# A change to a kernel

A Trainium2 kernel in raw Bass. Each change is traced through the code before it is run; then its result is given, and at the end why.

## The inputs

From the reference program:

~~~python
D_MODEL = 1024
BATCH = 1
SEQ = 1024
DEPTH = 1
EXPAND = 2
D_INNER = EXPAND * D_MODEL
D_CONV = D_INNER // 2
D_RET = D_INNER - D_CONV
RET_HEADS = 4
RET_QK_DIM = 256
RET_V_DIM = D_RET // RET_HEADS
CONV_WIDTH = 31
CHUNK = 128
ROPE_BASE = 10000.0
NORM_EPS = 1e-6
N_IN = 3 * D_CONV + 2 * RET_HEADS * RET_QK_DIM + 2 * D_RET
_first_inputs = first_inputs
_narrow_inputs = first_inputs
CHUNK_2 = 64
D_MIX = D_MODEL
HEAD_DIM = 64
GROUP_W = D_MIX // 4
A_GROUPS = GROUP_W // HEAD_DIM
A_BLOCK = 128
B_HEADS = GROUP_W // HEAD_DIM
B_PREV_CHUNKS = 8
B_BAND = (B_PREV_CHUNKS + 1) * CHUNK_2
REL_CLIP = 128
C_HEADS = GROUP_W // HEAD_DIM
IDX_HEADS = 8
IDX_DIM = 64
TOPK_MAX = 256
Q_BLOCK = 128
T5_BUCKETS = 32
T5_MAX_DIST = 128
N_MEM = 256
M_HEADS = GROUP_W // HEAD_DIM
DEEPNORM_ALPHA = (2 * DEPTH) ** 0.25
DEEPNORM_BETA = (8 * DEPTH) ** -0.25
LN_EPS = 1e-5
D_IN = sum(SPLITS)
_first_inputs_2 = second_inputs
_narrow_inputs_2 = second_inputs
CHUNK_3 = 64
D_FF = 2816
def setup_inputs(seed=0):
    out = dict(first_inputs(seed))
    for name, value in second_inputs(seed + 1).items():
        if name != "x":
            out[name + "_2"] = value
    for name, value in third_inputs(seed + 2).items():
        if name != "x":
            out[name + "_3"] = value
    return out
def setup_inputs(seed=0):
    import zlib
    import numpy as np
    out = dict(_drawn_inputs(seed))
    spreads = {}
    factors = {}
    for name, (base, spread) in spreads.items():
        noise = np.random.default_rng([zlib.crc32(name.encode()), seed]).standard_normal(out[name].shape)
        drawn = base * np.exp(spread * noise) if base else spread * noise
        out[name] = __import__('jax').numpy.asarray(drawn.astype(out[name].dtype))
    for name, factor in factors.items():
        out[name] = (out[name] * factor).astype(out[name].dtype)
    return out
~~~

## The kernel

This version passes the check below. Parts that the changes do not touch are left out, as marked.

~~~python
from contextlib import ExitStack
import numpy as np
import concourse.bass as bass
from concourse import mybir
F32 = mybir.dt.float32
F32R = mybir.dt.float32r
I32 = mybir.dt.int32
ACT = mybir.ActivationFunctionType
ALU = mybir.AluOpType
AXX = mybir.AxisListType.X
P = 128
S = 1024
D = 1024
KT = D // P
TT = S // P
# ... lines 16 to 56 left out
def build(nc, a, out):
# ... lines 58 to 70 left out
    with top:
# ... lines 72 to 969 left out
        ch_hi, ch_lo, ch_mm, ch_out, h2_lo_ok = (sem(x) for x in ("ch_hi", "ch_lo", "ch_mm", "ch_out", "h2_lo_ok"))
# ... lines 971 to 1195 left out
                    if j == 1:
                        out_lows(dve, at0 + 7)
                dve.wait_ge(sd_ok, g + 1)
                nc.vector.reciprocal(rv1, sd2).then_inc(rv_ok, 1)
                dve.wait_ge(rv_ok, g + 1)
                for j, t in enumerate(tokens):
                    finish(j, t)
                    out_lows(dve, at0 + 8 + j)
            for t in O_GROUPS[-1]:
                low_part(t)
        row2 = at(148, "row2", [P, TT, N_R2])
        kmT = at(172.25, "kmT", [P, 2, MEM])
        vm = at(174.25, "vm", [P, 2, MEM])
        b_row = at(16, "b_row", [1, N_R2])
        tie = at(16, "tie", [P, S])
        counted = at(13, "counted", [P, 2, S], mybir.dt.uint8)
        iws = at(205, "iws", [P, TT, 8])
        small3 = at(205.25, "small3", [P, 80])
        top_i = at(15.5, "top_i", [P, 3, 6], I32)
        top_f = at(15.625, "top_f", [P, 2, 6])
        def chan(name, i=0):
            return T2[name][0] + i
        def chan_at(o):
            if chan("iq") <= o < chan("mq"):
                return 84 + 4 * (o - chan("iq"))
            return 100 if o == chan("ik") else 20 + 4 * (o - chan("mq")) if o >= chan("mq") else 84 + 4 * o
        chT = [at(chan_at(o), f"ch{o}", [P, S]) for o in range(25)]
        relu = at(104, "relu", [P, 2, S])
        mem_sb = at(84, "mem_sb", [P, 2, D])
        memT = at(92, "memT", [P, KT, MEM])
        w_km = at(100, "w_km", [P, 2, D])
        w_vm = at(108, "w_vm", [P, KT, MEM])
        NR0 = 384
        def row_buffers(n):
            width = N_R2 - NR0 if n else NR0
            return (at(116 + KT * width / 256, f"row_hi{n}", [P, KT, width], F32R),
                    at(116, f"row_raw{n}", [P, KT, width]), at(116, f"row_lo{n}", [P, KT, width], F32R))
        w_row = [row_buffers(n) for n in range(2)]
        SC_AT = {t: sum((u + 1) * P for u in range(2, t)) for t in range(2, TT)}
        choice = at(184.5, "choice", [P, sum((u + 1) * P for u in range(2, TT))])
        ch_raw = [wt[:, 0, :, :], wt[:, 1, :, :], at(201, "ch_raw", [P, KT, P])[:]]
        ch_part_lo = [at(kb, f"ch_lo{i}", [P, KT, P], F32R) for i, kb in enumerate((5, 9, 201))]
        ch_part_hi = [at(kb, f"ch_hi{i}", [P, KT, P], F32R) for i, kb in enumerate((177, 104, 108, 176.5, 180.5))]
        mem_in, kv_mm, kv_ok, memT_mm, memT_ok = (sem("mem_in"), sem("kv_mm"), sem("kv_ok"), sem("memT_mm"),
                                                  sem("memT_ok"))
        b_in, wr_in, row_hi, row_lo, row_mm, row_ok, bq_ok, iws_ok = (sem(x) for x in (
            "b_in", "wr_in", "row_hi", "row_lo", "row_mm", "row_ok", "bq_ok", "iws_ok"))
        lg_mm, relu_ok, acc_ok = sem("lg_mm"), sem("relu_ok"), sem("acc_ok")
        corner_set, counts_ok, step_ok, cand_ok, thr_ok, tie_step = (sem("top_" + x) for x in (
            "corner", "counts", "step", "cand", "thr", "tie"))
        QB = [chan("bq"), chan("bq", 1), chan("cq"), chan("cq", 1), chan("mq"), chan("mq", 1)] + \
            [chan("iq", i) for i in range(4)]
        logits = [(t, g) for t in range(2, TT) for g in range(8)]
        groups = [("iq", 4, ACT.Identity, 0.125), ("ik", 1, ACT.Identity, 1.0), ("cg", 2, ACT.Silu, 1.0),
                  ("a_u", 2, ACT.Gelu_apprx_tanh, 1.0), ("a_g", 2, ACT.Silu, 1.0), ("bq", 2, ACT.Identity, 0.125),
# ... lines 1251 to 1256 stand in the diff
        mixedT = at(52, "mixedT", [P, KT, S])
        wsT = at(136, "wsT", [P, HEADS, P])
        a_row = at(138, "a_row", [1, HEADS * P])
        a_g_bc = at(132, "a_g_bc", [P, MEM])
        a_b_bc = at(133, "a_b_bc", [P, MEM])
        a_in, a_gelu, a_sd, a_mv, a_v_ok, a_mm, a_own, ws_ok, a_mul, a_mixed = (sem(x) for x in (
            "a_in", "a_gelu", "a_sd", "a_mv", "a_v_ok", "a_mm", "a_own", "ws_ok", "a_mul", "a_mixed"))
        st6a = small3[:, 0:48].rearrange("p (t s) -> p t s", s=6)
        mva = small3[:, 48:64].rearrange("p (t s) -> p t s", s=2)
        sda, rva = small3[:, 64:72], small3[:, 72:80]
        def ch_hi_of(n):
            return ch_part_hi[n if n < 3 else 3 if n % 2 == 0 else 4]
        def channel_weights(sp, n):
            if n >= 3:
                sp.wait_ge(ch_mm, n - 2)
            sp.dma_start(ch_raw[n % 3], a["w_ch2"][channels[n][0], :, :].rearrange("p (k c) -> p k c", k=KT))\
                .then_inc(ch_w[n % 3], 16)
        def channel_high(act, n):
            act.wait_ge(ch_w[n % 3], 16 * (n // 3 + 1))
            if n >= 3:
                act.wait_ge(ch_mm, max(1, n - 1))
            nc.scalar.activation(ch_hi_of(n)[:], ch_raw[n % 3], ACT.Copy).then_inc(ch_hi, 1)
        def channel_step(pe, n, i):
            h, k = divmod(i, KT)
            if i == 0:
                pe.wait_ge(ch_lo, n + 1)
                used = [m for m in range(n) if CH_PAIR[m] == CH_PAIR[n]]
                if used:
                    pe.wait_ge(ch_out, used[-1] + 1)
            last = products(pair[CH_PAIR[n]][:, h, :], [ch_hi_of(n)[:, k, :], ch_part_lo[n % 3][:, k, :]],
                            [x[:, k, h * HALF:(h + 1) * HALF] for x in h2_parts], k, KT)
            if i == 2 * KT - 1:
                last.then_inc(ch_mm, 1)
        def channel(pe, n, h):
            for k in range(KT):
                channel_step(pe, n, h * KT + k)
        def mix_sync(sp):
            for n in range(3, 8):
                channel_weights(sp, n)
            sp.wait_ge(row_mm, TT)
            sp.dma_start(w_row[0][1][:], a["w_row2"][:, :, 0:NR0]).then_inc(wr_in, 16)
            channel_weights(sp, 8)
            channel_weights(sp, 9)
            sp.wait_ge(relu_ok, len(logits))
            sp.wait_ge(acc_ok, len(logits))
            sp.dma_start(mem_sb[:], a["mem"].rearrange("(m p) d -> p m d", p=P)).then_inc(mem_in, 16)
            sp.dma_start(w_km[:], a["w_km"].rearrange("o p k -> p o k")).then_inc(mem_in, 16)
            sp.dma_start(w_vm[:], a["w_vm"]).then_inc(mem_in, 16)
            sp.wait_ge(row_mm, 2 * TT)
            sp.dma_start(a_g_bc[:], bcast(a["a_ln_g"], 0, MEM)).then_inc(a_in, 16)
            sp.dma_start(a_b_bc[:], bcast(a["a_ln_b"], 0, MEM)).then_inc(a_in, 16)
            sp.dma_start(wsT[:], a["a_wsT"]).then_inc(a_in, 16)
            sp.dma_start(a_row[:], a["a_bs"]).then_inc(a_in, 16)
            for n in range(10, N_CH):
                channel_weights(sp, n)
        def mix_gpsimd(pool):
            for n in range(N_CH):
                pool.wait_ge(ch_hi, n + 1)
                nc.gpsimd.tensor_tensor(ch_part_lo[n % 3][:], ch_raw[n % 3], ch_hi_of(n)[:].bitcast(F32),
                                        ALU.subtract).then_inc(ch_lo, 1)
            pool.wait_ge(ch_mm, N_CH)
            for c in range(2):
                pool.wait_ge(a_mul, c + 1)
                nc.gpsimd.tensor_tensor(mixedT[:, c, :], chT[chan("a_u", c)][:], chT[chan("a_g", c)][:],
                                        ALU.mult).then_inc(a_mixed, 1)
        def row_bank(j):
            return pair[3 * (j % 4 // 2)][:, j % 2, :]
        def row_columns(n):
            return (NR0, N_R2) if n else (0, NR0)
        def mix_tensor(pe):
            def row_projection(step, n):
                c0, c1 = row_columns(n)
                pe.wait_ge(row_lo, step + 1)
                pe.wait_ge(b_in, 16)
                for t in range(TT):
                    j = step * TT + t
                    if t >= 4:
                        pe.wait_ge(row_ok, j - 3)
                    bank = row_bank(j)[:, 0:c1 - c0]
                    for k in range(KT):
                        products(bank, [x[:, k, t * P:(t + 1) * P] for x in h2_parts],
                                 [w_row[n][i][:, k, :] for i in (0, 2)], k, KT, last=False)
                    nc.tensor.matmul(bank, ones_row[:], b_row[:, c0:c1], start=False, stop=True).then_inc(row_mm, 1)
            for n in (3, 4):
                for h in range(2):
                    channel(pe, n, h)
            pe.wait_ge(ch_out, 3)
            row_projection(0, 1)
# ... lines 1345 to 1350 stand in the diff
                    pe.wait_ge(relu_ok, n - 1)
                for c0 in range(0, (t + 1) * P, HALF):
                    w = min(HALF, (t + 1) * P - c0)
                    for r in (0, 64):
                        last = nc.tensor.matmul(pair[(n + r // 64) % 3][:, c0 // HALF, 0:w],
                                                chT[chan("iq", g // 2)][r:r + 64, t * P:(t + 1) * P],
# ... lines 1357 to 1363 stand in the diff
            pe.wait_ge(ch_out, 7)
            row_projection(1, 0)
            pe.wait_ge(mem_in, 48)
            for m in range(2):
                for k in range(KT):
                    last = nc.tensor.transpose(pair[1 + m][:, k // 4, k % 4 * P:(k % 4 + 1) * P],
                                               mem_sb[:, m, k * P:(k + 1) * P], ident[:])
                last.then_inc(memT_mm, 1)
            pe.wait_ge(memT_ok, 2)
            for o in range(2):
                for k in range(KT):
                    last = nc.tensor.matmul(pair[1][:, o, 0:MEM], w_km[:, o, k * P:(k + 1) * P], memT[:, k, :],
                                            start=(k == 0), stop=(k == KT - 1))
                last.then_inc(kv_mm, 1)
            for m in range(2):
                for k in range(KT):
                    last = nc.tensor.matmul(pair[2][:, m, 0:MEM], memT[:, k, m * P:(m + 1) * P], w_vm[:, k, :],
                                            start=(k == 0), stop=(k == KT - 1))
                last.then_inc(kv_mm, 1)
            pe.wait_ge(row_ok, 2 * TT)
            for n in range(7, SGU_AT):
                if n == 9:
                    pe.wait_ge(kv_ok, 4)
                for h in range(2):
                    channel(pe, n, h)
            pe.wait_ge(ws_ok, 1)
            pe.wait_ge(ch_out, 18)
            for c in range(2):
                for half in range(2):
                    for i in range(2):
                        g = 2 * c + i
                        nc.tensor.matmul(pair[c][64 * i:64 * i + 64, half, :], ones_row[:, 0:64],
                                         a_row[:, g * P:(g + 1) * P].rearrange("p (o s) -> p o s", o=1).broadcast_to(
                                             [1, 4, P]), start=True, stop=False)
                for t in range(TT):
                    pe.wait_ge(a_v_ok, t + 1)
                    for i in range(2):
                        g = 2 * c + i
                        last = nc.tensor.matmul(pair[c][64 * i:64 * i + 64, t // 4, t % 4 * P:(t % 4 + 1) * P],
                                                row2[:, t, g * 64:(g + 1) * 64], wsT[:, g, :], start=False,
                                                stop=(t % 4 == 3))
                last.then_inc(a_mm, 1)
            for n in range(SGU_AT, N_CH):
                if n in (LATE, LATE + 1):
                    pe.wait_ge(a_mul, n - LATE + 1)
                for h in range(2):
                    channel(pe, n, h)
        def mix_scalar(act):
            def row_high(step, n):
                act.wait_ge(wr_in, 16 * (step + 1))
                nc.scalar.activation(w_row[n][0][:], w_row[n][1][:], ACT.Copy).then_inc(row_hi, 1)
            def evacuate(n):
                o, func, scale = channels[n]
                act.wait_ge(ch_mm, n + 1)
                nc.scalar.activation(chT[o][:], flat(pair[CH_PAIR[n]]), func, bias=col("b_in_2", o),
                                     scale=scale).then_inc(ch_out, 1)
            def row_evacuation(step, n):
                c0, c1 = row_columns(n)
                for t in range(TT):
                    j = step * TT + t
                    act.wait_ge(row_mm, j + 1)
                    nc.scalar.activation(row2[:, t, c0:c1], row_bank(j)[:, 0:c1 - c0], ACT.Copy).then_inc(row_ok, 1)
            act.wait_ge(h_ok, TT)
            row_high(0, 1)
            act.wait_ge(bq_ok, 1)
            for n in range(5):
                act.wait_ge(ch_mm, n + 1)
                if n == 0:
                    channel_high(act, 3)
                    channel_high(act, 4)
                if n >= 3:
                    channel_high(act, n + 2)
                evacuate(n)
            act.wait_ge(h2_out[0], 48)
            act.wait_ge(h2_out[1], 48)
            row_evacuation(0, 1)
            for n, (t, g) in enumerate(logits):
                act.wait_ge(lg_mm, n + 1)
                if n >= 2:
                    act.wait_ge(acc_ok, n - 1)
                w = (t + 1) * P
# ... lines 1445 to 1451 stand in the diff
            act.wait_ge(ch_mm, 7)
            channel_high(act, 8)
            evacuate(6)
            row_evacuation(1, 0)
            act.wait_ge(row_ok, 2 * TT)
            nc.scalar.activation(row2[:, :, 0:MEM], row2[:, :, 0:MEM], ACT.Gelu_apprx_tanh).then_inc(a_gelu, 1)
            for m in range(2):
                act.wait_ge(memT_mm, m + 1)
                nc.scalar.activation(memT[:, :, m * P:(m + 1) * P],
                                     flat(pair[1 + m]).rearrange("p (k s) -> p k s", s=P), ACT.Copy).then_inc(memT_ok, 1)
            for i in range(4):
                act.wait_ge(kv_mm, i + 1)
                nc.scalar.activation((kmT if i < 2 else vm)[:, i % 2, :], pair[1 + i // 2][:, i % 2, 0:MEM],
                                     ACT.Copy).then_inc(kv_ok, 1)
            for n in range(7, N_CH):
                act.wait_ge(ch_mm, n + 1)
                if n + 2 < N_CH:
                    channel_high(act, n + 2)
                if n < LATE:
                    evacuate(n)
                if n == 12:
                    act.wait_ge(a_mv, 1)
                    nc.scalar.activation(sda, mva[:, :, 1], ACT.Sqrt, bias=eps5[:]).then_inc(a_sd, 1)
            for n in range(LATE, N_CH):
                evacuate(n)
        def mix_vector(dve):
            chain = Count(dve, a_own)
            def row_low(step, n):
                dve.wait_ge(row_hi, step + 1)
                nc.vector.tensor_tensor(w_row[n][2][:], w_row[n][1][:], w_row[n][0][:].bitcast(F32),
                                        ALU.subtract).then_inc(row_lo, 1)
            def gate_statistics():
                dve.wait_ge(a_gelu, 1)
                for t in range(TT):
                    chain.mark(nc.vector.bn_stats(st6a[:, t, :], row2[:, t, 0:MEM]))
                chain.settle()
                for t in range(TT):
                    last = nc.vector.bn_aggr(mva[:, t, :], st6a[:, t, :])
                last.then_inc(a_mv, 1)
                dve.wait_ge(a_in, 64)
                nc.vector.memset(wsT[64:128, :, 0:64], 0.0).then_inc(ws_ok, 1)
                dve.wait_ge(a_mv, 1)
                for t in range(TT):
                    chain.mark(nc.vector.scalar_tensor_tensor(row2[:, t, 0:MEM], row2[:, t, 0:MEM], mva[:, t, 0:1],
                                                              a_g_bc[:], ALU.subtract, ALU.mult))
            def gate_norm():
                dve.wait_ge(a_sd, 1)
                chain.mark(nc.vector.reciprocal(rva, sda))
                chain.settle()
                for t in range(TT):
                    nc.vector.scalar_tensor_tensor(row2[:, t, 0:MEM], row2[:, t, 0:MEM], rva[:, t:t + 1], a_b_bc[:],
                                                   ALU.mult, ALU.add).then_inc(a_v_ok, 1)
            def gate_product(c):
                dve.wait_ge(a_mm, c + 1)
                dve.wait_ge(ch_out, 9)
# ... lines 1507 to 1516 left out
            for n, o in enumerate(QB):
                last = nc.vector.tensor_scalar(col("b_in_2", o), col("b_in_2", o), 0.125, None, ALU.mult)
            last.then_inc(bq_ok, 1)
            row_low(0, 1)
            dve.wait_ge(row_ok, TT)
            nc.vector.tensor_scalar(iws[:], row2[:, :, R2["iw"][0]:N_R2], float(8 ** -0.5), None,
                                    ALU.mult).then_inc(iws_ok, 1)
            dve.wait_ge(iws_ok, 1)
            for n, (t, g) in enumerate(logits):
                w = (t + 1) * P
                sc = scores(t)
                dve.wait_ge(relu_ok, n + 1)
                if g == 0:
                    nc.vector.tensor_scalar(sc, relu[:, n % 2, 0:w], iws[:, t, g:g + 1], None,
                                            ALU.mult).then_inc(acc_ok, 1)
                else:
                    dve.wait_ge(acc_ok, n)
                    nc.vector.scalar_tensor_tensor(sc, relu[:, n % 2, 0:w], iws[:, t, g:g + 1], sc, ALU.mult,
                                                   ALU.add).then_inc(acc_ok, 1)
                if n == 18:
                    row_low(1, 0)
            dve.wait_ge(acc_ok, len(logits))
            for t in range(2, TT):
                last = nc.vector.memset(choice[0:64, SC_AT[t] + t * P + 64:SC_AT[t] + (t + 1) * P], 0.98 * LOWEST)
            last.then_inc(corner_set, 1)
            dve.wait_ge(corner_set, 1)
            found, room = top_f[:, 0, :], top_f[:, 1, :]
            thr, cand, step = top_i[:, 0, :], top_i[:, 1, :], top_i[:, 2, :]
            for t in range(2, TT):
                count(0, t, 0.0, ALU.is_ge)
            dve.wait_ge(counts_ok, 6)
            nc.vector.tensor_scalar(thr, found, TOPK - 0.5, 1.0, ALU.is_ge, ALU.subtract).then_inc(thr_ok, 1)
            dve.wait_ge(thr_ok, 1)
            nc.vector.tensor_scalar(cand, thr, 1 << 30, None, ALU.bitwise_xor).then_inc(cand_ok, 1)
            for n in range(31):
                bit = 30 - n
                dve.wait_ge(cand_ok, n + 1)
                for t in range(2, TT):
                    count(n + 1, t, cand[:, t - 2:t - 1].bitcast(F32), ALU.is_ge)
                dve.wait_ge(counts_ok, 6 * (n + 2))
                nc.vector.tensor_scalar(step, found, TOPK - 0.5, float(1 << bit), ALU.is_ge, ALU.mult).then_inc(step_ok, 1)
                dve.wait_ge(step_ok, n + 1)
                dve.wait_ge(thr_ok, n + 1)
                if bit:
                    nc.vector.scalar_tensor_tensor(cand, thr, 1 << (bit - 1), step, ALU.bitwise_xor,
                                                   ALU.bitwise_xor).then_inc(cand_ok, 1)
                nc.vector.tensor_tensor(thr, thr, step, ALU.bitwise_xor).then_inc(thr_ok, 1)
                if n == 8:
                    gate_statistics()
                if n == 12:
                    gate_norm()
                if n in (26, 28):
                    gate_product((n - 26) // 2)
            dve.wait_ge(thr_ok, 32)
            for t in range(2, TT):
# ... lines 1572 to 1577 stand in the diff
            least, room = top_i[:, 0, t - 2:t - 1].bitcast(F32), top_f[:, 1, t - 2:t - 1]
            dve.wait_ge(tie_step, n + 1)
            if i == 0:
                nc.vector.tensor_scalar(x, sc, least, None, ALU.is_equal).then_inc(tie_step, 1)
            elif i == 1:
                nc.vector.tensor_tensor_scan(out=x, data0=ones_col[:].broadcast_to([P, (t + 1) * P]), data1=x, initial=0.0,
                                             op0=ALU.mult, op1=ALU.add).then_inc(tie_step, 1)
            elif i == 2:
                nc.vector.tensor_scalar(x, x, room, None, ALU.is_le).then_inc(tie_step, 1)
            elif i == 3:
                nc.vector.scalar_tensor_tensor(x, sc, least, x, ALU.is_ge, ALU.mult).then_inc(tie_step, 1)
            elif i == 4:
                nc.vector.scalar_tensor_tensor(sc, sc, least, x, ALU.is_gt, ALU.max).then_inc(tie_step, 1)
            else:
                nc.vector.tensor_scalar(sc, sc, 1.0, -NEG, ALU.subtract, ALU.mult).then_inc(tie_step, 1)
        bias_b = [at(201, "bias_b0", [P, 2, BAND]), at(46, "bias_b1", [P, 2, BAND])]
        t5 = at(84, "t5", [P, HEADS, S])
        w_o2 = at(116, "w_o2", [P, KT, D])
        small_x = at(177, "small_x", [P, 32])
        nmax, sums, mx, rsum = small_x[:, 0:4], small_x[:, 4:12], small_x[:, 12:16], small_x[:, 16:24]
        sums_rep = at(178, "sums_rep", [P, 2, 2, 64])
        gated_rep = at(179, "gated_rep", [P, 2, P])
        def chan_keys(name):
            return lambda h: chT[chan(name, h // 2)][64 * (h % 2):64 * (h % 2) + 64, :]
        def row_values(name):
            at0 = R2[name][0]
            return lambda kt, h: row2[:, kt, at0 + h * 64:at0 + (h + 1) * 64]
        s_x, pt_x = at(36, "s_x", [P, 4, BAND]), at(5, "pt_x", [P, 4, BAND])
        s_c, pt_c = at(100, "s_c", [P, 4, S]), at(20, "pt_c", [P, 4, S])
        group_m = {"q": chan("mq"), "gate": chan("mg"), "out": 6, "span": lambda t: (0, 2), "bias": None, "mask": None,
                   "keys": lambda h: kmT[64 * (h % 2):64 * (h % 2) + 64, h // 2, :],
                   "v": lambda kt, h: vm[:, kt, h * 64:(h + 1) * 64], "s": s_x, "pt": pt_x}
        group_b = {"q": chan("bq"), "gate": chan("bg"), "out": 2, "span": lambda t: (max(0, t - 4), min(t + 1, 5)),
                   "bias": lambda h, t, w: bias_b[h // 2][:, h % 2, BAND - w:BAND], "mask": lambda t: None,
                   "keys": chan_keys("bk"), "v": row_values("bv"), "s": s_x, "pt": pt_x}
        group_c = {"q": chan("cq"), "gate": chan("cg"), "out": 4, "span": lambda t: (0, t + 1),
                   "bias": lambda h, t, w: t5[:, h, S - w:S],
                   "mask": lambda t: choice[:, SC_AT[t]:SC_AT[t] + (t + 1) * P] if t >= 2 else None,
                   "keys": chan_keys("ck"), "v": row_values("cv"), "s": s_c, "pt": pt_c}
        at_items = [(g, t, p) for g in (group_m, group_b, group_c) for t in range(TT) for p in range(2)]
        N_ITEMS, FIRST_B, FIRST_C = len(at_items), 2 * TT, 4 * TT
        def width(n):
            return at_items[n][0]["span"](at_items[n][1])[1] * P
        units = []
        last_unit = []
        for n in range(N_ITEMS):
            tiles = width(n) // P
            for hh in range(2):
                units += [(n, hh, k0, min(4, tiles - k0)) for k0 in range(0, tiles, 4)]
            last_unit.append(len(units))
        units_of = [[u for u in range(len(units)) if units[u][0] == n] for n in range(N_ITEMS)]
        t_bank = [pair[2][:, 0, :], pair[2][:, 1, :]]
        biased = [0]
        for n in range(N_ITEMS):
            biased.append(biased[-1] + (2 if at_items[n][0]["bias"] else 0))
        at_bias = [sem(f"at_bias{i}") for i in range(2)]
        at_c, atsc_mm, drained, maxed, sc_max, ex_ok = (sem("at_" + x) for x in (
            "t5", "sc", "drained", "maxed", "max", "exp"))
        attr_mm, pt_ok, pv_mm, inv_sums, rs_ok, rep_ok, mixed_ok, corner_ok = (sem("at_" + x) for x in (
            "tr", "pt", "pv", "inv", "rs", "rep", "mixed", "corner"))
        wo2_early = sem("wo2_early")
        def o_slot(m):
# ... lines 1640 to 1646 stand in the diff
            return (n % 2,)
        def free_when(n):
            users = [m for m in range(n) if set(score_banks(m)) & set(score_banks(n))]
            return users[-1] if users else None
        def score_view(n, hh):
            b = score_banks(n)
            return flat(pair[hh])[:, b[0] * HALF:b[0] * HALF + width(n)]
        def attend_sync(sp):
            sp.wait_ge(ch_mm, N_CH)
            sp.dma_start(bias_b[1][:], a["bias_b"][:, 2:4, :]).then_inc(at_bias[1], 16)
            sp.dma_start(bias_b[0][:], a["bias_b"][:, 0:2, :]).then_inc(at_bias[0], 16)
            sp.wait_ge(a_mixed, 2)
            sp.dma_start(t5[:], a["bias_c"]).then_inc(at_c, 16)
            sp.wait_ge(mixed_ok, FIRST_C)
            for k in range(2):
                sp.dma_start(w_o2[:, k, :], a["w_out2"][:, k, :]).then_inc(wo2_early, 16)
        def attend_tensor(pe):
            def scores(n):
                g, t, p = at_items[n]
                first, _ = g["span"](t)
                before = free_when(n)
                if before is not None:
                    if at_items[before][0]["bias"]:
                        pe.wait_ge(drained, biased[before + 1])
                    else:
                        pe.wait_ge(ex_ok, 2 * before + 2)
                for c0 in range(0, width(n), HALF):
                    w = min(HALF, width(n) - c0)
                    for hh in range(2):
                        r = 64 * hh
                        last = nc.tensor.matmul(pair[hh][:, score_banks(n)[c0 // HALF], 0:w],
                                                chT[g["q"] + p][r:r + 64, t * P:(t + 1) * P],
                                                g["keys"](2 * p + hh)[:, first * P + c0:first * P + c0 + w],
                                                start=True, stop=True)
                        if c0 + w == width(n):
                            last.then_inc(atsc_mm, 1)
            def transposes(n):
                for u in units_of[n]:
                    _, hh, k0, count = units[u]
                    pe.wait_ge(ex_ok, 2 * n + hh + 1)
                    if u >= 2:
                        pe.wait_ge(pt_ok, u - 1)
                    for k in range(count):
                        last = nc.tensor.transpose(t_bank[u % 2][:, k * P:(k + 1) * P],
                                                   at_items[n][0]["s"][:, n % 2 * 2 + hh, (k0 + k) * P:(k0 + k + 1) * P],
                                                   ident[:])
                    last.then_inc(attr_mm, 1)
            def values(n):
                g, t, p = at_items[n]
                first, tiles = g["span"](t)
                pe.wait_ge(pt_ok, last_unit[n])
                if n >= 2:
                    pe.wait_ge(mixed_ok, n - 1)
                for k in range(tiles):
                    for hh in range(2):
                        last = nc.tensor.matmul(o_slot(n)[64 * hh:64 * hh + 64, :], g["v"](first + k, 2 * p + hh),
                                                g["pt"][:, n % 2 * 2 + hh, k * P:(k + 1) * P],
                                                start=(k == 0), stop=(k == tiles - 1))
# ... lines 1705 to 1714 stand in the diff
                    values(n - 2)
        def attend_scalar(act):
            def exponent(n, hh):
                g, t, p = at_items[n]
                s_ = g["s"][:, n % 2 * 2 + hh, 0:width(n)]
                act.wait_ge(sc_max, 2 * n + hh + 1)
                if g["bias"] is None and n >= 2:
                    act.wait_ge(attr_mm, last_unit[n - 2])
                nc.scalar.activation(s_, s_ if g["bias"] else score_view(n, hh), ACT.Exp,
                                     bias=nmax[:, n % 2 * 2 + hh:n % 2 * 2 + hh + 1],
                                     accum_out=sums[:, n % 4 * 2 + hh:n % 4 * 2 + hh + 1]).then_inc(ex_ok, 1)
            def copies(n, hh):
                for u in units_of[n]:
                    _, h_, k0, count = units[u]
                    if h_ != hh:
                        continue
                    act.wait_ge(attr_mm, u + 1)
                    if n >= 2:
                        act.wait_ge(pv_mm, n - 1)
                    nc.scalar.activation(at_items[n][0]["pt"][:, n % 2 * 2 + hh, k0 * P:(k0 + count) * P],
                                         t_bank[u % 2][:, 0:count * P], ACT.Copy).then_inc(pt_ok, 1)
            for n in range(N_ITEMS + 1):
                for hh in range(2):
                    if n >= 1:
                        copies(n - 1, hh)
                    if n < N_ITEMS:
                        exponent(n, hh)
        def attend_vector(dve):
            def maxima(n, hh):
                g, t, p = at_items[n]
                w, i = width(n), n % 2 * 2 + hh
                s_, p_, m_ = g["s"][:, i, 0:w], score_view(n, hh), mx[:, i:i + 1]
                dve.wait_ge(atsc_mm, 2 * n + hh + 1)
# ... lines 1748 to 1754 stand in the diff
                    bias, mask = g["bias"](2 * p + hh, t, w), g["mask"](t)
# ... lines 1756 to 1762 stand in the diff
                        dve.wait_ge(drained, biased[n] + hh + 1)
# ... lines 1764 to 1771 stand in the diff
                    dve.wait_ge(pv_mm, n - 1)
                at0 = n % 4 * 2
                nc.vector.reciprocal(rsum[:, at0:at0 + 2], sums[:, at0:at0 + 2]).then_inc(inv_sums, 1)
                dve.wait_ge(inv_sums, n + 1)
                nc.vector.tensor_copy(sums_rep[:, n % 2, :, :], rsum[:, at0:at0 + 2].rearrange(
                    "p (h o) -> p h o", o=1).broadcast_to([P, 2, 64])).then_inc(rs_ok, 1)
            def mix(n):
                g, t, p = at_items[n]
                tok = slice(t * P, (t + 1) * P)
                dve.wait_ge(pv_mm, n + 1)
                nc.vector.tensor_tensor(gated_rep[:, n % 2, :], rep_slot(n), chT[g["gate"] + p][:, tok],
                                        ALU.mult).then_inc(rep_ok, 1)
                dve.wait_ge(rep_ok, n + 1)
                nc.vector.tensor_tensor(mixedT[:, g["out"] + p, tok], o_slot(n), gated_rep[:, n % 2, :],
                                        ALU.mult).then_inc(mixed_ok, 1)
            for n in range(N_ITEMS + 3):
                if n == FIRST_B:
                    for i, b in enumerate(bias_b):
                        dve.wait_ge(at_bias[i], 16)
                        nc.vector.memset(b[0:64, :, BAND - 64:BAND], NEG)
                        nc.vector.memset(b[64:128, :, 0:64], NEG).then_inc(corner_ok, 1)
                    dve.wait_ge(corner_ok, 2)
                if n == FIRST_C:
                    dve.wait_ge(at_c, 16)
                    nc.vector.memset(t5[0:64, :, S - 64:S], NEG).then_inc(corner_ok, 1)
                    dve.wait_ge(corner_ok, 3)
                if n < N_ITEMS:
                    maxima(n, 0)
                if 0 <= n - 1 < N_ITEMS:
                    reciprocals(n - 1)
                if n < N_ITEMS:
# ... lines 1803 to 1810 stand in the diff
                first_sync(sp)
                ret_sync(sp)
                out_sync(sp)
                mix_sync(sp)
                attend_sync(sp)
            @block.tensor
            def _(pe):
                first_tensor(pe)
                ret_tensor(pe)
                out_tensor(pe)
                mix_tensor(pe)
                attend_tensor(pe)
            @block.scalar
            def _(act):
                first_scalar(act)
                ret_scalar(act)
                out_scalar(act)
                mix_scalar(act)
                attend_scalar(act)
            @block.vector
            def _(dve):
                first_vector(dve)
                ret_vector(dve)
                out_vector(dve)
                mix_vector(dve)
                attend_vector(dve)
            @block.gpsimd
            def _(pool):
                ret_gpsimd(pool)
                mix_gpsimd(pool)
        clear_semaphores(keep=(wo2_early,))
        h3T = (at(84, "h3_hi", [P, KT, S], F32R), at(174, "h3_lo", [P, KT, S], F32R))
        p3_w = [sem(f"p3_w{s}") for s in range(2)]
        def w_i(n):
            return a["w_i3"][:, n, :]
        h3 = nc.dram_tensor("h3", (S, D), F32, kind="Internal").ap()
        ALPHA = float(2.0 ** 0.25)
        project_out("out2", lambda k, t: mixedT[:, k, t * P:(t + 1) * P], lambda k: w_o2[:, k, :],
                    [0, 1, 6, 7, 2, 3, 4, 5],
                    [(w_o2[:, k:k + 2, :], a["w_out2"][:, k:k + 2, :], n) for n, k in ((2, 6), (4, 2), (6, 4))], h2,
                    at(152, "xt2", [P, 2, D]), None, at(160, "small4", [P, 32]), at(161, "lg2", [P, D]),
                    at(165, "lb2", [P, D]), a["ln_g2"], a["ln_b2"], h3, hT=h3T, alpha=ALPHA,
                    bias=(at(169, "bo2", [P, D]), a["b_out2"]),
                    prefetch=lambda sp: load_rows(sp, w_i, 0, 2, p3_w, None), early=(wo2_early, 32),
                    split={"raw": mixedT, "x": (h3T[0], at(52, "mixed_lo", [P, KT, S], F32R)),
                           "w": (at(16, "w_o2_hi", [P, KT, D], F32R), at(116, "w_o2_lo", [P, KT, D], F32R))})
        clear_semaphores(keep=p3_w)
        p3 = at(16, "p3", [P, 2 * KT, S])
        masks = at(80, "masks", [P, LEVELS + 1, P], I32)
        vi = at(116, "vi", [P, TT, HALF])
        p3_parts = (at(156.5, "p3_hi", [P, 2, KT, P], F32R), at(164.5, "p3_lo", [P, 2, KT, P], F32R))
        win = [at(148 + 4.125 * i, f"win{i}", [P, S + 16]) for i in range(2)]
        pool_inv = at(15, "pool_inv", [P, 4, 16])
        pool_w = at(13, "pool_w", [P, 4, P])
        lbs = at(4.25, "lbs", [P, 8, 4])
        p3_mm, p3_out, p3_hi, p3_split, i_mm, i_out = sem("p3_mm"), sem("p3_out"), sem("p3_hi_ok"), sem("p3_split"), sem("i_mm"), sem("i_out")
        c3_in, win_step, lb_dve, lb_act = sem("c3_in"), sem("win_step"), sem("lb_dve"), sem("lb_act")
        with nc.Block() as block:
# ... lines 1869 to 1902 left out
            def _(dve):
# ... lines 1904 to 1917 left out
                for g, w in enumerate(POOL_WINDOWS):
# ... lines 1919 to 1922 left out
                    while m < w:
# ... lines 1924 to 1941 left out
        def upto(n, which):
            return sum(which(kind) for _, kind in items[:n + 1])
# ... lines 1944 to 1983 left out
        with nc.Block() as block:
            @block.vector
            def _(dve):
                def merge(n):
# ... lines 1988 to 1994 left out
                    m_ = masks[:, lev:lev + 1, :].broadcast_to([P, TT, P])
                    nc.vector.copy_predicated(score[:, h, :].rearrange("p (c s) -> p c s", s=P), m_,
# ... lines 1997 to 2406 left out
def layout(x):
    w1, w2, w3 = x["w_in"][0], x["w_in_2"][0], x["w_in_3"][0]
    b2 = x["b_in_2"][0]
    cut = np.cumsum([0, 256, 256, 256, 256, 256, 256, 256, 256, 256, 256, 256, 512, 64, 8, 256, 256])
    seg = dict(zip("a_u a_v a_g bq bk bv bg cq ck cv cg iq ik iw mq mg".split(), zip(cut[:-1], cut[1:])))
    def pick(m, names):
        return np.concatenate([m[..., seg[n][0]:seg[n][1]] for n in names], axis=-1)
# ... lines 2414 to 2431 left out
    sent = {
        "cols": np.concatenate([packed[n] for n, _ in COLUMNS], axis=1),
# ... lines 2434 to 2462 left out
~~~

## The check

Each version is built for the chip and then run in the instruction-level simulator with its race detector on. The run must end, and the outputs must be finite and agree with the reference within bounds. A version can fail by a data race, a semaphore race, a deadlock, NaN or inf, wrong values, a read of memory that it has not written, or a refusal by the build. The simulator fills memory that was never written with NaN and refuses most reads of bytes that still belong to an earlier tile.

## Change 1, to the kernel above

~~~diff
--- before.py
+++ after.py
@@ -1251,6 +1251,7 @@
                   ("bk", 2, ACT.Identity, 1.0), ("bg", 2, ACT.Silu, 1.0), ("cq", 2, ACT.Identity, 0.125),
                   ("ck", 2, ACT.Identity, 1.0), ("mq", 2, ACT.Identity, 0.125), ("mg", 2, ACT.Silu, 1.0)]
         channels = [(chan(name, i), func, scale) for name, count, func, scale in groups for i in range(count)]
+        N_TIES, TIES_AHEAD = 6 * (TT - 2), 24
         N_CH, LATE, FILL = len(channels), 21, (5, 6)
         SGU_AT = 19
         CH_PAIR = [2, 0, 3, 1, 2, 3, 3] + [n % 4 for n in range(7, SGU_AT)] + [2, 3, 0, 1, 2, 3]
@@ -1345,6 +1346,7 @@
             pe.wait_ge(ch_out, 5)
             pe.wait_ge(row_ok, TT)
             at_fill = 0
+            logit_cols = [sum(logits[m][0] - 1 for m in range(0, n + 1, 2)) for n in range(0, len(logits), 2)]
             for n in range(0, len(logits), 2):
                 t, g = logits[n]
                 if n >= 2:
@@ -1357,7 +1359,7 @@
                                                 chT[chan("ik")][r:r + 64, c0:c0 + w], start=True, stop=True)
                         if c0 + w == (t + 1) * P:
                             last.then_inc(lg_mm, 1)
-                while at_fill < (n + 2) * 4 * KT // len(logits):
+                while at_fill < 4 * KT * (logit_cols[n // 2] - 6) // (logit_cols[-1] - 6):
                     channel_step(pe, FILL[at_fill // (2 * KT)], at_fill % (2 * KT))
                     at_fill += 1
             pe.wait_ge(relu_ok, len(logits))
@@ -1445,7 +1447,7 @@
                 nc.scalar.activation(relu[:, n % 2, 0:w], flat(pair[n % 3])[:, 0:w], ACT.Relu).then_inc(relu_ok, 1)
                 if n == 16:
                     row_high(1, 0)
-                if n == 24:
+                if n == 33:
                     act.wait_ge(ch_mm, 6)
                     channel_high(act, 7)
                     evacuate(5)
@@ -1572,6 +1574,8 @@
                 count(32, t, thr[:, t - 2:t - 1].bitcast(F32), ALU.is_gt)
             dve.wait_ge(counts_ok, 6 * 33)
             nc.vector.tensor_scalar(room, found, -1.0, float(TOPK), ALU.mult, ALU.add).then_inc(tie_step, 1)
+            for n in range(TIES_AHEAD):
+                tie_operation(dve, n)
         def tie_operation(dve, n):
             t, i = 2 + n // 6, n % 6
             sc, x = choice[:, SC_AT[t]:SC_AT[t] + (t + 1) * P], tie[:, 0:(t + 1) * P]
@@ -1640,7 +1644,6 @@
             return pair[3][:, m % 2, 0:P]
         def rep_slot(m):
             return pair[3][:, m % 2, P:2 * P]
-        N_TIES = 6 * (TT - 2)
         def score_banks(n):
             if width(n) > HALF:
                 return (0, 1)
@@ -1705,10 +1708,12 @@
                 pe.wait_ge(rs_ok, n + 1)
                 nc.tensor.transpose(rep_slot(n), sums_rep[:, n % 2, :, :].rearrange("p h d -> p (h d)"),
                                     ident[:]).then_inc(pv_mm, 1)
-            pe.wait_ge(ch_out, N_CH)
+            pe.wait_ge(ch_out, N_CH - 2)
             for n in range(N_ITEMS + 2):
                 if n < N_ITEMS:
                     scores(n)
+                if n == 0:
+                    pe.wait_ge(ch_out, N_CH)
                 if 0 <= n - 1 < N_ITEMS:
                     transposes(n - 1)
                 if n >= 2:
@@ -1748,7 +1753,7 @@
                 if n >= 2:
                     dve.wait_ge(ex_ok, 2 * (n - 2) + hh + 1)
                 if g["bias"] is None:
-                    nc.vector.reduce_max(m_, p_, AXX).then_inc(maxed, 1)
+                    nc.vector.tensor_reduce(nmax[:, i:i + 1], p_, op=ALU.max, axis=AXX, negate=True).then_inc(sc_max, 1)
                 else:
                     if n >= 2:
                         dve.wait_ge(attr_mm, last_unit[n - 2])
@@ -1756,7 +1761,7 @@
                     if mask is None:
                         nc.vector.tensor_tensor_reduce(out=s_, in0=p_, in1=bias, scale=1.0, scalar=LOWEST,
                                                        op0=ALU.add, op1=ALU.max, accum_out=m_).then_inc(maxed, 1)
-                        dve.wait_ge(maxed, 2 * n + hh + 1)
+                        dve.wait_ge(maxed, biased[n] + hh + 1)
                         dve.sem_inc(drained, 1)
                     else:
                         nc.vector.tensor_tensor(s_, p_, bias, ALU.add).then_inc(drained, 1)
@@ -1764,8 +1769,8 @@
                         dve.wait_ge(tie_step, 1 + 6 * (t - 1))
                         nc.vector.tensor_tensor_reduce(out=s_, in0=s_, in1=mask, scale=1.0, scalar=LOWEST,
                                                        op0=ALU.add, op1=ALU.max, accum_out=m_).then_inc(maxed, 1)
-                dve.wait_ge(maxed, 2 * n + hh + 1)
-                nc.vector.tensor_scalar(nmax[:, i:i + 1], m_, -1.0, None, ALU.mult).then_inc(sc_max, 1)
+                    dve.wait_ge(maxed, biased[n] + hh + 1)
+                    nc.vector.tensor_scalar(nmax[:, i:i + 1], m_, -1.0, None, ALU.mult).then_inc(sc_max, 1)
             def reciprocals(n):
                 dve.wait_ge(ex_ok, 2 * n + 2)
                 if n >= 2:
@@ -1803,8 +1808,8 @@
                     maxima(n, 1)
                 if n >= 3:
                     mix(n - 3)
-                if n < N_TIES:
-                    tie_operation(dve, n)
+                if TIES_AHEAD + n < N_TIES:
+                    tie_operation(dve, TIES_AHEAD + n)
         with nc.Block() as block:
             @block.sync
             def _(sp):
~~~

### Trace

1. The hunks in order.
 - (a) `N_TIES, TIES_AHEAD = 6 * (TT - 2), 24` moves a definition up and adds one.
 - (b) `logit_cols` is a new Python list in `mix_tensor`; the `while at_fill < ...` bound changes (channels 5 and 6, pair 3, `ch_mm`).
 - (c) ACT's `channel_high(act, 7)` and `evacuate(5)` move from n == 24 to n == 33.
 - (d) DVE issues 24 tie operations at the end of the top-k search (`tie`, `choice`, `tie_step`).
 - (e) The old `N_TIES` line goes.
 - (f) PE waits `ch_out` for 23 before `scores(0)`, and for 25 after it.
 - (g) Unbiased maxima become one `tensor_reduce(..., negate=True)` into `nmax`, with `sc_max`.
 - (h) `maxed` waits become `biased[n] + hh + 1`, and the negation moves into the biased branch.
 - (i) The attend loop issues ties from 24 on.

2. Names. TT = 8, so N_TIES = 36. `tie_operation` is defined in `build` after `mix_vector`, but `mix_vector(dve)` is called only in the later Block, so the name is bound by then. `logit_cols` reads `logits` from the enclosing scope.

3. Fill schedule. `logits` has 48 entries, t = 2..7, eight each. Even m gives t-1 four times per t, so the cumulative values are 1,2,3,4, 6,8,10,12, 15,18,21,24, 28,32,36,40, 45,50,55,60, 66,72,78,84. The bound is 32*(c-6)//78. First trips: c = 1 gives a negative bound and the loop does not run; c = 10 gives 1. Middle: c = 40 gives 1088//78 = 13; c = 45 (n = 32) gives 1248//78 = 16 exactly. Last: c = 84 gives 32. All 32 steps are issued, so both FILL channels finish and `ch_mm` reaches 7 before the later `pe.wait_ge(ch_out, 7)`.

4. Does ACT's n == 33 wait lock up? At n = 32, PE needs `relu_ok` 31, issues logits 32 and 33 (`lg_mm` 34), then steps 13..15 of channel 5, whose last matmul makes `ch_mm` 6. Channel 5 step 0 needs `ch_lo` 6, and pair 3 was last used by channel 2, so `ch_out` 3. ACT issued `channel_high(5)` and `channel_high(6)` in its first loop, so the pool can give both `ch_lo` 6 and 7. ACT at n = 33 has `lg_mm` 34, gives `relu_ok` 34, and then waits for `ch_mm` 6, which PE reaches without any later relu. At n = 34 PE needs `relu_ok` 33, issues its logits, then `channel_step(6, 0)` waits for `ch_out` 6. `evacuate(5)` gives that right after `ch_mm` 6. No cycle.

5. Would the old n == 24 position have mattered? Channel 5 now ends at n = 32, so an ACT wait at 24 would have stopped `relu_ok` at 25. The move to 33 matches the new schedule. Sync: `channel_weights(8)` waits `ch_mm` 6 and `channel_weights(9)` waits 7, both reached without sync's later waits. The DMA for `w_row[0]`, needed by ACT at n = 16, stands before both, behind `row_mm` 8 and channel 7's `ch_mm` 5.

6. Buffers around the moved pair. `channel_high(7)` writes `ch_part_hi[4]`, last used by channel 5. Its wait `ch_mm` max(1, 6) = 6 covers those matmuls. `evacuate(5)` reads pair 3, while logits use `(n + r // 64) % 3`, that is pairs 0 to 2. No bank conflict. Channel 6 overwrites pair 3 only after `ch_out` 6.

7. Ties ahead. Does `tie` at 16 to 20 KiB hold anything live at that point? `b_row` is at 16 and is read by the row projections. DVE has passed `gate_statistics`, which waits `a_gelu`; ACT issues that after `row_ok` 16, hence after all `row_mm`. Those reads are finished. Pool and ACT work meanwhile in 5 to 13, 201 to 205 and 176.5 to 184.5. `choice` takes 33*128*4 = 16896 bytes, 184.5 to 201. Disjoint.

8. Tie counts. The `room` instruction brings `tie_step` to 1; operation n waits for n+1 and adds one. Operations 0..23 leave 25, covering t = 2..5. The attend loop issues 24+n while 24+n < 36, so n = 0..11, ending at 37. Group C begins at item 32, and its waits `1 + 6 * (t - 1)` for t = 2 and 7 ask for 7 and 37. Each operation waits for its predecessor, so the same-engine read-after-write warning of the Trainium skill ("VectorE: DVE Perf Modes") is met. `thr` was waited at 32 and `room` is waited through `tie_step`.

9. Early `scores(0)`. The channels order is iq 0-3, ik 4, cg 5-6, a_u 7-8, a_g 9-10, bq 11-12, bk 13-14, bg 15-16, cq 17-18, ck 19-20, mq 21-22, mg 23-24. `ch_out` 23 means mq is in `chT`. `kmT` is covered by `kv_ok` 4. Width 256 gives `score_banks(0)` = (0,), so the matmuls write bank 0 of pairs 0 and 1. CH_PAIR for 21..24 is 0, 1, 2, 3: pairs 0 and 1 are evacuated at `ch_out` 23, and ACT still reads only pairs 2 and 3. The rest of PE's work waits for 25, including the transposes in pair 2 and outputs in pair 3.

10. Does the early maxima(0) write over live weights? `small_x` at 177 lies inside `ch_part_hi[3]` (176.5 to 180.5), which channel 24 uses. ACT evacuates channels from LATE on only after its loop has waited `ch_mm` 25. So `ch_out` 23 already implies that channel 24's matmuls completed. `nmax` is written after `atsc_mm`, later still. The suspicion closes on the line `for n in range(LATE, N_CH): evacuate(n)` standing after that loop. Likewise `s_x` and `pt_x` are written by ACT after `evacuate(24)`; the `counted` overlap with `pt_x` is covered by `counts_ok` waits ahead of `sc_max`.

11. Negated reduce. The operand is one PSUM tensor and the output a [P,1] fp32 in SBUF, legal for VectorE. Result -max is what `tensor_scalar(..., -1.0)` made. Whether `negate` acts on the result is the builder's matter and the Trainium skill does not say; the name and the deleted multiplication agree. The write to `nmax` column i follows `ex_ok` 2*(n-2)+hh+1, so exponent(n-2) has read it. ACT waits `sc_max` 2n+hh+1, still one increment per half in both branches.

12. `maxed` counts. Items 0..15 no longer increment it. biased[16] = 0, so item 16 waits 1 and 2; item 17 has biased 2 and waits 3 and 4; item 47 has biased 62 and waits 63 and 64. Both biased paths, masked or not, add one `maxed` per half. `drained` uses the same numbers as before. The negation in the biased branch follows its wait, so `m_` is complete.

13. Weighing. The riskiest new access is `scores(0)` with its maxima before the last two evacuations; it closes by CH_PAIR's 0, 1 for channels 21 and 22 and by the late evacuations following `ch_mm` 25. The fill schedule meets ACT's wait exactly at 16 steps. The remaining doubt is the meaning and acceptance of `negate=True`. The forecast is a pass.

Verdict before the run: it passes the check (chance of passing: 90 in 100).

### Result

The version passed the check. It also gave the right result on a Trainium2 chip.

## Why change 1 passed

A near version deadlocked:

~~~text
DeadlockException: Deadlock detected!
simulate(): machine quiescent with 54 timeline(s) still parked — deadlock:
  core 0 I-11961: parked on SemWait { wait: SyncWait { sync_type: semaphore, id: 207, ant_name: Some("relu_ok"), wait_mode: sem_ge_imm, wait_value: Some(26), wait_reg: None }, receive_overhead_ns: 11 }
  core 0 I-13879: parked on SemWait { wait: SyncWait { sync_type: semaphore, id: 158, ant_name: Some("ch_hi"), wait_mode: sem_ge_imm, wait_value: Some(8), wait_reg: None }, receive_overhead_ns: 35 }
[cut]
~~~

From that version to this one:

~~~diff
--- before.py
+++ after.py
@@ -1360,5 +1360,5 @@
                         if c0 + w == (t + 1) * P:
                             last.then_inc(lg_mm, 1)
-                while at_fill < 4 * KT * logit_cols[n // 2] // logit_cols[-1]:
+                while at_fill < 4 * KT * (logit_cols[n // 2] - 6) // (logit_cols[-1] - 6):
                     channel_step(pe, FILL[at_fill // (2 * KT)], at_fill % (2 * KT))
                     at_fill += 1
@@ -1448,5 +1448,5 @@
                 if n == 16:
                     row_high(1, 0)
-                if n == 24:
+                if n == 33:
                     act.wait_ge(ch_mm, 6)
                     channel_high(act, 7)
~~~

The easiest place to break it is the ring between PE and ACT. PE needs `relu_ok` n - 1 before logits n, while ACT needs `ch_mm` 6, which takes 16 channel steps. In the near version ACT waits at `if n == 24:`, having brought `relu_ok` to 25. PE passes n = 26, where `32 * 32 // 84` gives only 12 steps, and then needs `relu_ok` 27 at n = 28. The message shows a wait for `relu_ok` 26, likely DVE's at n = 25, and one for `ch_hi` 8, likely Pool's for channel 7, whose `channel_high` stands behind ACT's wait. The message does not print PE's and ACT's own waits.

Here `if n == 33:` keeps it right. PE at n = 32 needs only `relu_ok` 31, issues both logits and reaches `32 * 39 // 78` = 16 steps, so `ch_mm` 6 arrives. The new bound also stops exactly before channel 6, whose first step waits for `ch_out` 6. The bound alone would not help: with it, n = 26 gives 10 steps. The old bound with 33 gives 17 steps at n = 32 and by count also closes (not run). The rule comes from the code's waits.

The trace in hindsight. The forecast was right. Steps 3 to 5 decided it: 13 steps at c = 40, 16 at c = 45, and an ACT wait at 24 that stops `relu_ok` at 25, which is the near version's deadlock. Step 7 is false in "Pool and ACT work meanwhile in 5 to 13, 201 to 205 and 176.5 to 184.5": ACT also evacuates into `chT`, with mq and mg at 20 to 36 and others from 84, and Pool writes `mixedT` from 52. These too miss `tie` at 16 to 20 and `choice` at 184.5 to 201, so its conclusion stands. Step 4 is false in "pair 3 was last used by channel 2": `row_bank` also puts the first row projection in pair 3, after channel 2, and `pe.wait_ge(row_ok, TT)` ahead of the logits covers its evacuation, so that conclusion stands too. Step 11 left the meaning of `negate=True` open; the pass in the simulator and the right result on the chip settle it for this kernel.

To carry over. When filler work is redistributed over a software-pipelined loop, recount at which trip the filler reaches the count another engine waits for, and check that this engine's own signals before that wait suffice for the producer to reach that trip.
